# A change to a kernel

A Trainium2 kernel in Tile for eight cores. Each change is traced through the code before it is run; then its result is given, and at the end why.

## The reference

~~~python
import math
import jax, jax.numpy as jnp
from jax import lax
import numpy as np
D_MODEL = 1024
BATCH = 1
SEQ = 256
DEPTH = 2
RET_HEADS = 4
RET_QK_DIM = D_MODEL // RET_HEADS
RET_V_DIM = 2 * RET_QK_DIM
RET_QK_TOTAL = RET_HEADS * RET_QK_DIM
RET_V_TOTAL = RET_HEADS * RET_V_DIM
RET_IN_COLS = 2 * RET_QK_TOTAL + 2 * RET_V_TOTAL
RET_CHUNK = 128
ROPE_BASE = 10000.0
CONV_WIDTH = 3
D_FF = 7 * D_MODEL // 2
N_EXPERTS = 8
TOP_K = 2
NORM_EPS = 1e-6
kernel_name = "hybrid_retention_shortconv_moe"
def _rmsnorm(x, g):
    xf = x.astype(jnp.float32)
    y = xf * lax.rsqrt(jnp.mean(xf * xf, axis=-1, keepdims=True) + NORM_EPS)
    return (y * g.astype(jnp.float32)).astype(x.dtype)
def _rotary(t, pos):
    d = t.shape[-1]
    inv_freq = ROPE_BASE ** (-jnp.arange(0, d, 2, dtype=jnp.float32) / d)
    ang = pos[:, None] * inv_freq[None, :]
    cos = jnp.cos(ang)[None, :, None, :]
    sin = jnp.sin(ang)[None, :, None, :]
    t1, t2 = t[..., : d // 2], t[..., d // 2:]
    return jnp.concatenate([t1 * cos - t2 * sin, t1 * sin + t2 * cos], axis=-1)
def _retention(xn, w_in, w_out):
    b, s, _ = xn.shape
    proj = (xn @ w_in).astype(jnp.float32)
    q = proj[..., :RET_QK_TOTAL].reshape(b, s, RET_HEADS, RET_QK_DIM)
    k = proj[..., RET_QK_TOTAL:2 * RET_QK_TOTAL].reshape(b, s, RET_HEADS, RET_QK_DIM)
    v = proj[..., 2 * RET_QK_TOTAL:2 * RET_QK_TOTAL + RET_V_TOTAL].reshape(b, s, RET_HEADS, RET_V_DIM)
    g = proj[..., 2 * RET_QK_TOTAL + RET_V_TOTAL:]
    pos = jnp.arange(s, dtype=jnp.float32)
    q = _rotary(q, pos)
    k = _rotary(k, pos) * (RET_QK_DIM ** -0.5)
    nc = s // RET_CHUNK
    def to_chunks(t):
        return t.reshape(b, nc, RET_CHUNK, RET_HEADS, t.shape[-1]).transpose(1, 0, 3, 2, 4)
    qc, kc, vc = to_chunks(q), to_chunks(k), to_chunks(v)
    log_gamma = jnp.log(1.0 - 2.0 ** (-5.0 - jnp.arange(RET_HEADS, dtype=jnp.float32)))
    idx = jnp.arange(RET_CHUNK, dtype=jnp.float32)
    diff = idx[:, None] - idx[None, :]
    causal = diff >= 0
    intra_decay = jnp.where(causal[None], jnp.exp(jnp.where(causal, diff, 0.0)[None] * log_gamma[:, None, None]), 0.0)
    q_decay = jnp.exp((idx[None, :] + 1.0) * log_gamma[:, None])
    k_decay = jnp.exp((RET_CHUNK - 1.0 - idx[None, :]) * log_gamma[:, None])
    chunk_decay = jnp.exp(RET_CHUNK * log_gamma)
    def step(state, inp):
        q_i, k_i, v_i = inp
        scores = jnp.einsum('bhid,bhjd->bhij', q_i, k_i) * intra_decay[None]
        inner = jnp.einsum('bhij,bhje->bhie', scores, v_i)
        cross = jnp.einsum('bhid,bhde->bhie', q_i * q_decay[None, :, :, None], state)
        new_state = state * chunk_decay[None, :, None, None] + jnp.einsum(
            'bhjd,bhje->bhde', k_i * k_decay[None, :, :, None], v_i)
        return new_state, inner + cross
    state0 = jnp.zeros((b, RET_HEADS, RET_QK_DIM, RET_V_DIM), jnp.float32)
    _, o = lax.scan(step, state0, (qc, kc, vc))
    o = o.transpose(1, 0, 3, 2, 4).reshape(b, s, RET_HEADS, RET_V_DIM)
    o = o * lax.rsqrt(jnp.mean(o * o, axis=-1, keepdims=True) + NORM_EPS)
    o = jax.nn.silu(g) * o.reshape(b, s, RET_V_TOTAL)
    return o.astype(xn.dtype) @ w_out
def _short_conv(xn, w_in, w_conv, w_out):
    s = xn.shape[1]
    proj = xn @ w_in
    gate_b = proj[..., :D_MODEL]
    gate_c = proj[..., D_MODEL:2 * D_MODEL]
    h = proj[..., 2 * D_MODEL:]
    u = (gate_c * h).astype(jnp.float32)
    u_pad = jnp.pad(u, ((0, 0), (CONV_WIDTH - 1, 0), (0, 0)))
    wc = w_conv.astype(jnp.float32)
    y = sum(wc[j][None, None, :] * u_pad[:, j:j + s, :] for j in range(CONV_WIDTH))
    y = gate_b.astype(jnp.float32) * y
    return y.astype(xn.dtype) @ w_out
def _swiglu(xn, w_gate, w_up, w_down):
    return (jax.nn.silu(xn @ w_gate) * (xn @ w_up)) @ w_down
def _moe_swiglu(xn, w_router, w_gate_e, w_up_e, w_down_e):
    b, s, d = xn.shape
    t = xn.reshape(b * s, d)
    logits = (t @ w_router).astype(jnp.float32)
    top_vals, top_idx = lax.top_k(logits, TOP_K)
    top_w = jax.nn.softmax(top_vals, axis=-1)
    gates = jnp.sum(jax.nn.one_hot(top_idx, N_EXPERTS, dtype=jnp.float32) * top_w[..., None], axis=1)
    out = jnp.zeros((b * s, d), jnp.float32)
    for e in range(N_EXPERTS):
        h = jax.nn.silu(t @ w_gate_e[e]) * (t @ w_up_e[e])
        out = out + gates[:, e:e + 1] * (h @ w_down_e[e]).astype(jnp.float32)
    return out.astype(xn.dtype).reshape(b, s, d)
def setup_float32(seed: int = 0) -> dict:
    key = jax.random.key(0)
    ks = jax.random.split(key, 24)
    def w(k, shape, fan_in):
        return jax.random.normal(k, shape, jnp.float32) * (fan_in ** -0.5)
    def gain(k):
        return 1.0 + 0.02 * jax.random.normal(k, (D_MODEL,), jnp.float32)
    return {
        "x": jax.random.normal(ks[0], (BATCH, SEQ, D_MODEL), jnp.float32),
        "norm_mix0": gain(ks[1]),
        "ret_w_in": w(ks[2], (D_MODEL, RET_IN_COLS), D_MODEL),
        "ret_w_out": w(ks[3], (RET_V_TOTAL, D_MODEL), RET_V_TOTAL),
        "norm_ffn0": gain(ks[4]),
        "ffn_w_gate": w(ks[5], (D_MODEL, D_FF), D_MODEL),
        "ffn_w_up": w(ks[6], (D_MODEL, D_FF), D_MODEL),
        "ffn_w_down": w(ks[7], (D_FF, D_MODEL), D_FF),
        "norm_mix1": gain(ks[8]),
        "conv_w_in": w(ks[9], (D_MODEL, 3 * D_MODEL), D_MODEL),
        "conv_w": w(ks[10], (CONV_WIDTH, D_MODEL), CONV_WIDTH),
        "conv_w_out": w(ks[11], (D_MODEL, D_MODEL), D_MODEL),
        "norm_ffn1": gain(ks[12]),
        "moe_router": w(ks[13], (D_MODEL, N_EXPERTS), D_MODEL),
        "moe_w_gate": w(ks[14], (N_EXPERTS, D_MODEL, D_FF), D_MODEL),
        "moe_w_up": w(ks[15], (N_EXPERTS, D_MODEL, D_FF), D_MODEL),
        "moe_w_down": w(ks[16], (N_EXPERTS, D_FF, D_MODEL), D_FF),
        "norm_final": gain(ks[17]),
    }
def reference_float32(x, norm_mix0, ret_w_in, ret_w_out, norm_ffn0, ffn_w_gate, ffn_w_up, ffn_w_down,
              norm_mix1, conv_w_in, conv_w, conv_w_out, norm_ffn1, moe_router, moe_w_gate,
              moe_w_up, moe_w_down, norm_final):
    mixer_params = [(norm_mix0, ret_w_in, ret_w_out), (norm_mix1, conv_w_in, conv_w, conv_w_out)]
    ffn_params = [(norm_ffn0, ffn_w_gate, ffn_w_up, ffn_w_down),
                  (norm_ffn1, moe_router, moe_w_gate, moe_w_up, moe_w_down)]
    h = x
    for i in range(DEPTH):
        mp = mixer_params[i]
        if i % 2 == 0:
            h = h + _retention(_rmsnorm(h, mp[0]), mp[1], mp[2])
        else:
            h = h + _short_conv(_rmsnorm(h, mp[0]), mp[1], mp[2], mp[3])
        fp = ffn_params[i]
        if i % 2 == 0:
            h = h + _swiglu(_rmsnorm(h, fp[0]), fp[1], fp[2], fp[3])
        else:
            h = h + _moe_swiglu(_rmsnorm(h, fp[0]), fp[1], fp[2], fp[3], fp[4])
    return _rmsnorm(h, norm_final)
_drawn_inputs = setup_float32
def setup_float32(seed=0):
    import zlib
    import numpy as np
    out = dict(_drawn_inputs(seed))
    spreads = {}
    factors = {}
    for name, (base, spread) in spreads.items():
        noise = np.random.default_rng([zlib.crc32(name.encode()), seed]).standard_normal(out[name].shape)
        drawn = base * np.exp(spread * noise) if base else spread * noise
        out[name] = __import__('jax').numpy.asarray(drawn.astype(out[name].dtype))
    for name, factor in factors.items():
        out[name] = (out[name] * factor).astype(out[name].dtype)
    return out
def setup_inputs():
    return {k: jnp.asarray(v).astype(jnp.bfloat16) for k, v in setup_float32(0).items()}
def reference(**inputs):
    out = reference_float32(**{k: v.astype(jnp.float32) for k, v in inputs.items()})
    return jax.tree.map(lambda v: v.astype(jnp.bfloat16), out)
~~~

## The kernel

This version passes the check below. Parts that the changes do not touch are left out, as marked.

~~~python
import numpy as np
import ml_dtypes
from concourse import mybir
import concourse.bass as bass
BF = mybir.dt.bfloat16
HF = mybir.dt.float16
F32 = mybir.dt.float32
I32 = mybir.dt.int32
U32 = mybir.dt.uint32
ALU = mybir.AluOpType
ACT = mybir.ActivationFunctionType
AX = mybir.AxisListType
CORES = ("core_a", "core_b", "hbm")
EPS = 1e-6
SYNC = mybir.DependencyInfo(mybir.DependencyClass.Sync, mybir.DependencyReason.DATA)
D = 1024
FF = 3584
def input_shard_spec():
    return {
        "ret_w_out": (CORES, None),
        "norm_ffn0": (CORES,),
        "ffn_w_gate": (None, CORES),
# ... lines 23 to 32 left out
def _tables():
# ... lines 34 to 39 left out
    dec = np.where(diff[None] >= 0, np.exp(np.maximum(diff, 0)[None] * lg[:, None, None]), 0.0)
    dec = np.repeat(dec, 2, axis=0).reshape(8 * 128, 256)
    hot = np.zeros((8, 128, 16), np.float32)
    for r in range(8):
# ... lines 44 to 51 left out
def kernel(tc, ins, outs):
    nc = tc.nc
    tabs = [nc.inline_tensor(t, name=f"tab{i}") for i, t in enumerate(_tables())]
    with tc.sbuf_pool(name="persist", bufs=1) as P, tc.sbuf_pool(name="big", bufs=1) as BP:
        bufs = [
            P.tile([128, 2, 8, 128], HF, name="rX"),
            P.tile([128, 2112], HF, name="gX"),
            P.tile([128, 8, 2, 128], BF, name="h3all"),
            P.tile([8, 256], BF, name="ssr"),
            P.tile([8, 256], F32, name="ss1"),
            P.tile([8, 256], F32, name="ss2"),
            P.tile([128, 8, 18], F32, name="lgr"),
# ... lines 64 to 67 left out
def _body(tc, ins, out, cc, P, BP, bufs, tabs):
    nc = tc.nc
    V, S, G, T, Y = nc.vector, nc.scalar, nc.gpsimd, nc.tensor, nc.sync
# ... lines 71 to 81 left out
    WGU = 16384
    E0 = 7 * WGU
    R4, R5, R6 = 4 * WGU, 5 * WGU, 6 * WGU
    place = {
        "wq": E0, "wro": E0 + 16384, "wfg": E0 + 20480, "wfd": E0 + 34816, "wci": E0 + 43008, "wco": E0 + 49152,
        "t1": R6, "t2": R6 + 2048, "xn": R4, "sg": R6 + 6144, "qk": R6 + 8192, "diag": R6 + 10240,
        "junk": R6 + 13312,
        "x_sb": R5, "xT": R5 + 4096, "v": R5 + 8192, "osq": R5 + 9216, "aT": R5 + 10240, "orb": R5 + 11264,
        "rope": R5 + 12288, "dec": R5 + 13312, "sT": R5 + 13824, "orow": R5 + 14592, "xo": R5 + 15104,
        "tg": E0 + 1024, "ts": E0 + 3072, "hh": E0 + 5120, "rg1": E0, "inv1": E0 + 7168, "rb1": E0 + 8192,
        "r2": E0 + 9216, "cg": E0 + 10240, "u": E0 + 11264, "yv": E0 + 12320, "yb": E0 + 13344, "yT": E0 + 14368,
        "h3s": E0 + 14880, "lgs": E0 + 15392,
        "xTo": E0 + 13344, "rg0": R6 + 4096, "inv0": R6 + 5120, "f1": R6 + 12288, "rtmp": E0 + 15488, "gfr": R4 + 4096, "hT": E0, "wd0": E0 + 16384, "wd1": E0 + 30720, "wd2": 0, "wd3": WGU, "hgf": E0 + 45056, "yt": E0 + 49152, "snd0": R4, "snd1": R4 + 3072,
    }
    def sb(shape, dt, name, bufs=1, tag=None):
        if name in place:
            return BP.tile(shape, dt, name=name, offset=place[name], tag=name, bufs=bufs)
        return P.tile(shape, dt, name=name, tag=tag or name, bufs=bufs)
    def xch(dst, src, **kw):
        sem = sems.pop(0)
        inc = cc.remote_dma_broadcast_einops(dst, src, remote_sem=sem, **kw)
        cc.wait_inc(sem, inc, acquire=[dst])
    def a2a(dst, src):
        xch(dst, src, rearrange="R P S F -> S P R F")
    def ag(dst, src):
        xch(dst, src, repeat="R p f -> S p R f")
    def ag_rows(dst, src):
        xch(dst, src, repeat="R p f -> S (R p) f")
    queue = []
    def ld(dst, src, w=6):
        i = Y.dma_start(out=dst, in_=src)
        if len(queue) >= w:
            tc.add_manual_dep(i.ins, queue[-w].name, SYNC, reason="bounded prefetch queue")
        queue.append(i.ins)
# ... lines 116 to 121 left out
    S.dma_start(out=gl0[:], in_=ins["norm_mix0"].rearrange("(k p) -> k p", p=128))
# ... lines 123 to 132 left out
    wfg = sb([128, 8, 896], BF, "wfg")
    wfd = sb([112, 4, 1024], BF, "wfd")
    wci = sb([128, 8, 384], BF, "wci")
    wco = sb([128, 1024], BF, "wco")
# ... lines 137 to 139 left out
    offs = [1024 + hd * 256, hd * 256, 2048 + pid * 256, 4096 + pid * 256]
    for j, o in enumerate(offs):
        for kh in range(2):
            Y.dma_start(out=wq[:, kh * 4:kh * 4 + 4, j * 256:(j + 1) * 256], in_=win[:, kh * 4:kh * 4 + 4, bass.ds(o, 256)])
# ... lines 144 to 155 left out
    for kk in range(4):
        ld(wfd[:, kk, :], ins["ffn_w_down"][kk * 112:(kk + 1) * 112, :], 4)
    wcs = ins["conv_w_in"].rearrange("(k p) c -> p k c", p=128)
    for j in (1, 2, 0):
# ... lines 160 to 167 left out
    def load_gu(c):
        t = BP.tile([128, 8, 2, 512], BF, name=f"wgu{c}", offset=c * WGU, tag=f"wgu{c}")
        wgu.append(t)
        for k in range(8):
            ld(t[:, k, 0, :], wgs[:, k, c * 512:(c + 1) * 512])
            ld(t[:, k, 1, :], wus[:, k, c * 512:(c + 1) * 512])
# ... lines 174 to 184 left out
    epst = sb([128, 1], F32, "epst")
    zer = sb([128, 512], BF, "zer")
    V.memset(zer[:], 0.0)
    G.memset(identf[:], 0.0)
    G.affine_select(out=identf[:], in_=identf[:], compare_op=ALU.not_equal, fill=1.0, base=0, pattern=[[-1, 128]], channel_multiplier=1)
    V.tensor_copy(ident[:], identf[:])
    V.tensor_copy(identh[:], identf[:])
    V.memset(epst[:], EPS)
    V.memset(onesf[:], 1.0)
    V.memset(ones[:], 1.0)
    V.memset(onesd[:], 1.0 / D)
    G.memset(upper[:], 0.0)
    G.affine_select(out=upper[:], in_=upper[:], compare_op=ALU.is_ge, fill=1.0, base=0, pattern=[[-1, 128]], channel_multiplier=1)
    G.iota(iota[:], pattern=[[1, 256]], base=0, channel_multiplier=0, allow_small_or_imprecise_dtypes=True)
    G.tensor_scalar(ident8[:], identf[:], 0.125, None, op0=ALU.mult)
    G.dma_start(out=gl[0:8, :], in_=ins["norm_ffn1"].rearrange("(k p) -> k p", p=128))
# ... lines 201 to 204 left out
    scr = sb([128, 1], F32, "scr")
    def rsqrt(o, i, scale=1.0):
        S.activation(o, i, ACT.Abs_reciprocal_sqrt, scale=scale, bias=epst[:])
    def preload(f):
        S.activation(scr[:], epst[:], f)
# ... lines 210 to 215 left out
    ssrow = sb([1, 256], F32, "ssrow")
    rbc = sb([128, 256], F32, "rbc")
    gfin = sb([128, 4, 1, 32], F32, "gfin")
    g8 = sb([128, 24], F32, "g8")
    rtg = sb([128, 8], F32, "rtg")
    with tc.psum_pool(name="pw", bufs=1) as PW:
        psa = tc.psum_pool(name="psa", bufs=7)
        PS = psa.__enter__()
        wt = PW.tile([128, 512], F32, name="wt")
        def ps():
            return PS.tile([128, 512], F32, name="ps", tag="ps")
        def psb():
            return PS.tile([128, 1024], BF, name="psb", tag="ps")
        def warm(n):
            for _ in range(n):
                T.matmul(wt[:], zer[:, 0:128], zer[:], start=True, stop=True)
        for _ in range(7):
            t = ps()
            T.matmul(t[:], zer[:, 0:128], zer[:], start=True, stop=True)
        ssq = sb([128, 2], F32, "ssq")
        rt = sb([128, 2], F32, "rt")
# ... lines 237 to 240 left out
        def psh():
            return PS.tile([128, 1024], HF, name="psh", tag="ps")
        preload(ACT.Abs_reciprocal_sqrt)
        warm(3)
        pts = [psh(), psh()]
        for h in range(2):
            S.activation(junk[:], x_sb[:, h, :], ACT.Square, accum_out=ssq[:, h:h + 1])
            rsqrt(rt[:, h:h + 1], ssq[:, h:h + 1], 1.0 / D)
            V.tensor_scalar(xn[:, h, :], x_sb[:, h, :], rt[:, h:h + 1], None, op0=ALU.mult)
            for k in range(8):
                T.transpose(pts[k // 4][:, (k % 4) * 256 + h * 128:(k % 4) * 256 + h * 128 + 128], xn[:, h, k * 128:(k + 1) * 128], identh[:])
            if h == 0:
                pg = psb()
                T.transpose(pg[:, 0:8], gl0[:], ident[0:8, 0:8])
                V.tensor_copy(g8[:, 0:8], pg[:, 0:8])
                warm(2)
        warm(1)
        for k in range(4):
            for kb in range(2):
                kk = kb * 4 + k
                src = pts[kb][:, k * 256:(k + 1) * 256]
                if kb:
                    S.activation(xT[:, kk, :], src, ACT.Copy, scale=g8[:, kk:kk + 1])
                else:
                    V.tensor_scalar(xT[:, kk, :], src, g8[:, kk:kk + 1], None, op0=ALU.mult)
        preload(ACT.Silu)
        diag = sb([128, 2, 256], F32, "diag")
        G.tensor_scalar(inv[:], ssq[:], 1.0 / D, EPS, op0=ALU.mult, op1=ALU.add)
        G.tensor_tensor(inv[:], inv[:], rt[:], op=ALU.mult)
        for h in range(2):
            G.tensor_scalar(diag[:, 0, h * 128:(h + 1) * 128], identf[:], rt[:, h:h + 1], None, op0=ALU.mult)
            G.tensor_scalar(diag[:, 1, h * 128:(h + 1) * 128], identf[:], inv[:, h:h + 1], None, op0=ALU.mult)
        def proj(col, pdst, c0, lo=0, hi=8):
            for i, k in list(enumerate((0, 4, 1, 5, 2, 6, 3, 7)))[lo:hi]:
                T.matmul(pdst[:, c0:c0 + 256], wq[:, k, col:col + 128], xT[:, k, :], start=(i == 0), stop=(i == 7))
        qk = sb([128, 2, 2, 256], HF, "qk")
        t1 = sb([128, 2, 256], F32, "t1")
# ... lines 278 to 280 left out
        for w in range(2):
            pq = ps()
            for dt in range(2):
                proj(w * 256 + dt * 128, pq, dt * 256)
            pv = pq[:].rearrange("p (a b) -> p a b", a=2)
            V.tensor_tensor(t1[:], pv, cos, op=ALU.mult)
            V.tensor_tensor(t2[:], pv, sin, op=ALU.mult)
            V.tensor_tensor(qk[:, w, 0, :], t1[:, 0, :], t2[:, 1, :], op=ALU.subtract)
            V.tensor_tensor(qk[:, w, 1, :], t1[:, 1, :], t2[:, 0, :], op=ALU.add)
        v = sb([128, 2, 256], HF, "v")
        pv_ = ps()
# ... lines 292 to 310 left out
        H = [slice(0, 128), slice(128, 256)]
        for h in range(2):
            po = ps()
            pos_.append(po[:, 0:256].rearrange("p (a b) -> p a b", a=2))
            for e in range(2):
                es = slice(e * 128, (e + 1) * 128)
                T.matmul(po[:, es], v[:, 0, es], sT[:, H[h]], start=True, stop=(h == 0))
                if h:
                    T.matmul(po[:, es], v[:, 1, es], sT[:, 256:384], start=False, stop=True)
            S.activation(osq[:, :, H[h]], pos_[h], ACT.Square)
        S.activation(sg[:, 0, :], pgt[0][:, 0:256], ACT.Silu)
        proj(896, pgt[1], 0, 0, 5)
# ... lines 323 to 329 left out
        for h in range(2):
            V.tensor_tensor(aT[:, :, H[h]], sg[:, :, H[h]], pos_[h], op=ALU.mult)
        preload(ACT.Abs_reciprocal_sqrt)
        sgo = sb([128, 2, 8, 128], HF, "sgo", tag="b4")
        orb = sb([128, 256], F32, "orb")
        def banks():
            return [ps(), ps()]
        def col(pp_, r):
            return pp_[r // 4][:, (r % 4) * 128:(r % 4 + 1) * 128]
        def v4(t):
            return t[:].rearrange("p (a b) -> p a b", a=4)
        def bc(t, h, n, parts=128):
            return t[0:parts, H[h]].unsqueeze(1).to_broadcast([parts, n, 128])
        pyo = [banks(), banks()]
        def out_proj(h, rs):
            for r in rs:
                for e in range(2):
                    T.matmul(col(pyo[h], r), wro[:, e, r * 128:(r + 1) * 128], aT[:, e, H[h]], start=(e == 0), stop=(e == 1))
        out_proj(0, range(8))
        out_proj(1, range(4))
        prb = ps()
        T.matmul(prb[:, 0:256], sel[:], ssr[:], start=True, stop=True)
        rsqrt(orb[:], prb[:, 0:256])
        out_proj(1, range(4, 8))
        for h in range(2):
# ... lines 355 to 360 left out
        T.transpose(ptx[:, 256:269], gl[:], ident[0:13, 0:13])
        S.copy(g8[:, 8:21], ptx[:, 256:269])
        S.copy(xTo[:], ptx[:, 0:256])
        pr = ps()
        T.matmul(pr[:], onesf[:], diag[:].rearrange("p a b -> p (a b)"), start=True, stop=True)
        rg0 = sb([128, 256], F32, "rg0")
        inv0 = sb([128, 256], F32, "inv0")
        S.activation(rg0[:], pr[:, 0:256], ACT.Copy, scale=g8[:, 16:17])
        S.copy(inv0[:], pr[:, 256:512])
        pf = ps()
        T.matmul(pf[:, 0:128], ones[0:1, :], gfr[:].rearrange("o q c -> o (q c)"), start=True, stop=True)
        S.copy(gfin[:].rearrange("p q o c -> p (q o c)"), pf[:, 0:128])
        for c in range(4, 6):
            load_gu(c)
        warm(2)
        def psum8(h):
            p = ps()
            for r in range(8):
                T.matmul(p[:, 0:128], identh[:], rX[:, h, r, :], start=(r == 0), stop=(r == 7))
            return p
        def ssum(hT_, dst_ss, h):
            S.activation(sqT[:, H[h]], hT_[:, H[h]], ACT.Square)
            p = ps()
            T.matmul(p[0:1, 0:128], onesf[:, 0:1], sqT[:, H[h]], start=True, stop=True)
            S.copy(ssrow[:, H[h]], p[0:1, 0:128])
            ag_rows(dst_ss[:, H[h]], ssrow[:, H[h]])
        def rstd(ss, h, scale, prev, r=None):
            p2 = ps()
            T.matmul(p2[:, 0:128], onesd[:], ss[:, H[h]], start=True, stop=True)
            rr = r if r is not None else sb([128, 256], F32, "rtmp")
            rsqrt(rr[:, H[h]], p2[:, 0:128])
            V.tensor_tensor(scale[:, H[h]], rr[:, H[h]], prev[:, H[h]], op=ALU.mult)
            return p2
        def res1(h):
            p = psum8(h)
            V.tensor_tensor(h1T[:, H[h]], p[:, 0:128], xTo[:, H[h]], op=ALU.add)
            V.tensor_tensor(hg[:, H[h]], h1T[:, H[h]], rg0[:, H[h]], op=ALU.mult)
            ag(gX[:, h], hg[:, H[h]])
        rg1 = sb([128, 256], F32, "rg1")
        inv1 = sb([128, 256], F32, "inv1")
        f1 = sb([128, 256], F32, "f1")
        res1(0)
# ... lines 403 to 405 left out
        ssum(h1T, ss1, 1)
        hh = sb([112, 2, 4, 128], HF, "hh")
        tgs = {}
        def gu(h, mm):
            pgu = ps()
            for j in range(2):
                m = mm * 2 + j
                for w in range(2):
                    c = w * 448 + m * 112
                    for k in range(8):
                        T.matmul(pgu[0:112, (j * 2 + w) * 128:(j * 2 + w + 1) * 128], wfg[:, k, c:c + 112], gX[:, h, k, :],
                                 start=(k == 0), stop=(k == 7))
            tgs[h, mm] = pgu[0:112, :].rearrange("p (j w f) -> p j w f", j=2, w=2)
        def act(h, mm):
            pv4 = tgs[h, mm]
            tg = sb([112, 2, 2, 128], F32, "tg")
            ts_ = sb([112, 2, 128], F32, "ts", bufs=2)
            V.tensor_tensor(tg[:].rearrange("p j w f -> p (j w) f"), pv4.rearrange("p j w f -> p (j w) f"), bc(f1, h, 4, 112), op=ALU.mult)
            S.activation(ts_[:], tg[:, :, 0, :], ACT.Silu)
            V.tensor_tensor(hh[:, h, mm * 2:mm * 2 + 2, :], ts_[:], tg[:, :, 1, :], op=ALU.mult)
        sg2 = sb([128, 2, 8, 128], HF, "sg2", tag="b4")
        def evac8(dst, py):
            S.copy(dst[:, 0:4, :], v4(py[0]))
            V.tensor_copy(dst[:, 4:8, :], v4(py[1]))
        def down_half(h, py, rs):
            for r in rs:
                for k in range(4):
                    T.matmul(col(py, r), wfd[:, k, r * 128:(r + 1) * 128], hh[:, h, k, :], start=(k == 0), stop=(k == 3))
        def down(h):
            py = banks()
            down_half(h, py, range(8))
            evac8(sg2[:, h], py)
            a2a(rX[:, h], sg2[:, h])
        def res2(h):
            p = psum8(h)
            V.tensor_tensor(h2T[:, H[h]], p[:, 0:128], h1T[:, H[h]], op=ALU.add)
            V.tensor_tensor(hg[:, H[h]], h2T[:, H[h]], rg1[:, H[h]], op=ALU.mult)
            ag(gX[:, h], hg[:, H[h]])
        gu(0, 0)
        p2s = [rstd(ss1, h, f1, inv0, rbc) for h in range(2)]
        preload(ACT.Silu)
        act(0, 0)
        for h in range(2):
            V.scalar_tensor_tensor(inv1[:, H[h]], p2s[h][:, 0:128], EPS, rbc[:, H[h]], op0=ALU.add, op1=ALU.mult)
        V.tensor_scalar(rg1[:], rbc[:], g8[:, 17:18], None, op0=ALU.mult)
        gu(0, 1)
        act(0, 1)
        gu(1, 0)
        down(0)
        act(1, 0)
        gu(1, 1)
        act(1, 1)
        preload(ACT.Abs_reciprocal_sqrt)
        res2(0)
        pyd = banks()
        down_half(1, pyd, range(0, 4))
        ssum(h2T, ss2, 0)
        down_half(1, pyd, range(4, 8))
        evac8(sg2[:, 1], pyd)
        a2a(rX[:, 1], sg2[:, 1])
        load_gu(6)
        rb1 = sb([128, 256], F32, "rb1")
        r2 = sb([128, 256], F32, "r2")
        cg = sb([128, 256], F32, "cg")
        u = sb([128, 258], F32, "u")
        yv = sb([128, 256], F32, "yv")
        yb = sb([128, 256], F32, "yb")
        yT = sb([128, 256], HF, "yT")
        G.memset(u[:, 0:2], 0.0)
        sg3 = sb([128, 2, 8, 128], HF, "sg3", tag="b4")
        def conv_in(h):
            pc = ps()
            for j in (1, 2, 0):
                for k in range(8):
                    T.matmul(pc[:, j * 128:(j + 1) * 128], wci[:, k, j * 128:(j + 1) * 128], gX[:, h, k, :], start=(k == 0), stop=(k == 7))
            return pc
        def conv_raw(h, pc):
            S.copy(cg[:, H[h]], pc[:, 128:256])
            V.tensor_tensor(cg[:, H[h]], cg[:, H[h]], pc[:, 256:384], op=ALU.mult)
        def conv_mid(h, pc):
            hs = H[h]
            b0 = h * 128
            S.activation(r2[:, hs], rb1[:, hs], ACT.Square)
            V.tensor_tensor(yb[:, hs], pc[:, 0:128], rb1[:, hs], op=ALU.mult)
            V.tensor_tensor(u[:, b0 + 2:b0 + 130], cg[:, hs], r2[:, hs], op=ALU.mult)
            V.tensor_scalar(yv[:, hs], u[:, b0 + 2:b0 + 130], g8[:, 20:21], None, op0=ALU.mult)
            V.scalar_tensor_tensor(yv[:, hs], u[:, b0 + 1:b0 + 129], g8[:, 19:20], yv[:, hs], op0=ALU.mult, op1=ALU.add)
            V.scalar_tensor_tensor(yv[:, hs], u[:, b0:b0 + 128], g8[:, 18:19], yv[:, hs], op0=ALU.mult, op1=ALU.add)
            V.tensor_tensor(yT[:, hs], yv[:, hs], yb[:, hs], op=ALU.mult)
        def conv_out(h):
            py = banks()
            for r in range(8):
                T.matmul(col(py, r), wco[:, r * 128:(r + 1) * 128], yT[:, H[h]], start=True, stop=True)
            evac8(sg3[:, h], py)
            a2a(rX[:, h], sg3[:, h])
        pcA = conv_in(0)
        conv_raw(0, pcA)
        warm(2)
        res2(1)
        rstd(ss2, 0, rb1, inv1)
        ssum(h2T, ss2, 1)
        conv_mid(0, pcA)
# ... lines 508 to 510 left out
        conv_out(0)
        rstd(ss2, 1, rb1, inv1)
        conv_mid(1, pcB)
        warm(3)
        conv_out(1)
        gown = sb([128, 1], F32, "gown")
        gj = sb([128, 8], F32, "gj")
        V.tensor_tensor(gj[:], g8[:, 8:16], hot[:, 0:8], op=ALU.mult)
        V.tensor_reduce(gown[:], gj[:], axis=AX.X, op=ALU.add)
        V.tensor_scalar(rtg[:], rtr[:], gown[:], None, op0=ALU.mult)
        for h in range(2):
            p = psum8(h)
            V.tensor_tensor(h3T[:, H[h]], p[:, 0:128], h2T[:, H[h]], op=ALU.add)
            S.activation(sqT[:, H[h]], h3T[:, H[h]], ACT.Square)
            if h == 0:
                warm(3)
        pl = ps()
        for h in range(2):
            T.matmul(pl[:, h * 9:h * 9 + 8], h3T[:, h * 128:(h + 1) * 128], rtg[:], start=True, stop=True)
        for h in range(2):
            T.matmul(pl[:, h * 9 + 8:h * 9 + 9], sqT[:, h * 128:(h + 1) * 128], onesf[:, 0:1], start=True, stop=True)
        lgs = sb([128, 18], F32, "lgs")
        V.tensor_copy(lgs[:], pl[:, 0:18])
# ... lines 534 to 542 left out
        PB = psb_.__enter__()
        def ps():
            return PB.tile([128, 512], F32, name="ps", tag="ps", bufs=2)
        def psb():
            return PB.tile([128, 1024], BF, name="psb", tag="ps", bufs=2)
        dd = [PB.tile([128, 512], F32, name=f"dd{i}") for i in range(5)]
        for t in dd:
            T.matmul(t[:], zer[:, 0:128], zer[:], start=True, stop=True)
        lg = sb([128, 18], F32, "lg")
        V.tensor_reduce(lg[:], lgr[:].rearrange("p r c -> p c r"), axis=AX.X, op=ALU.add)
        lgv = lg[:].rearrange("p (h c) -> p h c", h=2)
        rr_ = sb([128, 2, 1], F32, "rr_")
        rsqrt(rr_[:], lgv[:, :, 8:9], 1.0 / D)
        preload(ACT.Silu)
        rsd = rr_[:].rearrange("p h o -> p (h o)")
# ... lines 558 to 563 left out
        for h in range(2):
            V.max(top[:, h, :], lgv[:, h, 0:8])
        for h in range(2):
            V.max_index(tix[:, h, :], top[:, h, :], lgv[:, h, 0:8])
        V.tensor_copy(tif[:], tix[:, :, 0:2])
        V.tensor_scalar(tm[:], tif[:], hot[:, 8:9], None, op0=ALU.is_equal)
        V.tensor_tensor(mkb[:], tm[:, :, 0], tm[:, :, 1], op=ALU.add)
        pp = ps()
        T.matmul(pp[:, 4:5], ones[:], mkb[:, 0:1], start=True, stop=False, skip_group_check=True)
        T.matmul(pp[:, 4:5], ones[:], mkb[:, 1:2], start=False, stop=True, skip_group_check=True)
        T.matmul(pp[:, 0:2], upper[:], mkb[:], start=True, stop=False, skip_group_check=True)
        T.matmul(pp[:, 1:2], ones[:], mkb[:, 0:1], start=False, stop=True, skip_group_check=True)
        warm(3)
        pos = sb([128, 2], F32, "pos")
        cnt = sb([128, 1], I32, "cnt")
        mrs = sb([128, 2], F32, "mrs")
        V.tensor_tensor(mk[:], tm[:, :, 0], tm[:, :, 1], op=ALU.add)
        V.tensor_tensor(mrs[:], mk[:], rsd, op=ALU.mult)
        V.tensor_scalar(cnt[:], pp[:, 4:5], 1.0, None, op0=ALU.max)
        V.tensor_copy(pos[:], pp[:, 0:2])
        cntf = sb([128, 1], F32, "cntf")
        onehot = sb([128, 2, 256], BF, "onehot")
        for h in range(2):
            V.tensor_scalar(onehot[:, h, :], iota[:], pos[:, h:h + 1], mrs[:, h:h + 1], op0=ALU.is_equal, op1=ALU.mult)
        cntv = T.value_load(cnt[0:1, 0:1], min_val=1, max_val=256)
        sr = T.shape_register(4)
        T.move_shape([sr], [[(1, cntv)]])
        def dyn(ap):
            return ap.shape_from_register(sr)
        xs = sb([128, 8, 256], BF, "xs", tag="b4")
        for k2 in range(4):
            px = dd[k2]
            for j in range(2):
                k = k2 * 2 + j
                for h in range(2):
                    T.matmul(dyn(px[:, j * 256:(j + 1) * 256]), h3all[:, k, h, :], dyn(onehot[:, h, :]), start=(h == 0), stop=(h == 1))
            for j in range(2):
                k = k2 * 2 + j
                if k2 % 2:
                    S.activation(xs[:, k, :], px[:, j * 256:(j + 1) * 256], ACT.Copy, scale=g8[:, 8 + k:9 + k])
                else:
                    V.tensor_scalar(xs[:, k, :], px[:, j * 256:(j + 1) * 256], g8[:, 8 + k:9 + k], None, op0=ALU.mult)
        warm(2)
        wd = [sb([128, 28, 256], BF, f"wd{q}") for q in range(2)]
        hT = sb([128, 28, 256], BF, "hT")
        wds = ins["moe_w_down"][0].rearrange("(k p) d -> p k d", p=128)
        def load_wd(q):
            for k2 in range(14):
                ld(wd[q][:, k2 * 2:k2 * 2 + 2, :], wds[:, k2 * 2:k2 * 2 + 2, q * 256:(q + 1) * 256])
# ... lines 613 to 615 left out
        lj = sb([128, 8], F32, "lj")
        z = sb([128, 2], F32, "z")
        gw = sb([128, 2], F32, "gw")
        pgm = sb([128, 2, 256], BF, "pgm")
        gs = sb([128, 2, 256], BF, "gs")
        for m in range(28):
            t = dd[m % 3]
            for w in range(2):
                for k in range(8):
                    T.matmul(dyn(t[:, w * 256:(w + 1) * 256]), wgu[m // 4][:, k, w, (m % 4) * 128:(m % 4 + 1) * 128],
                             dyn(xs[:, k, :]), start=(k == 0), stop=(k == 7))
            ts_ = sb([128, 256], F32, "mts", bufs=3)
            S.activation(ts_[:], t[:, 0:256], ACT.Silu)
            V.tensor_tensor(hT[:, m, :], ts_[:], t[:, 256:512], op=ALU.mult)
            if m % 4 == 3 and m < 8:
                wd.append(sb([128, 28, 256], BF, f"wd{len(wd)}"))
                load_wd(len(wd) - 1)
            if m == 3:
                V.tensor_scalar(cntf[:], cnt[:], 128.5, None, op0=ALU.is_gt)
            if m in (4, 6):
                h = (m - 4) // 2
                V.tensor_tensor(lj[:], lgv[:, h, 0:8], hot[:, 0:8], op=ALU.mult)
                V.tensor_reduce(le[:, h:h + 1], lj[:], axis=AX.X, op=ALU.add)
            if m == 8:
                V.scalar_tensor_tensor(z[:], le[:], 2.0, top[:, :, 0], op0=ALU.mult, op1=ALU.subtract)
                V.tensor_tensor(z[:], z[:], top[:, :, 1], op=ALU.subtract)
            if m == 9:
                V.tensor_tensor(z[:], z[:], rsd, op=ALU.mult)
            if m == 11:
                S.activation(gw[:], z[:], ACT.Tanh, scale=0.5)
            if m == 13:
                V.tensor_scalar(gw[:], gw[:], 0.5, 0.5, op0=ALU.mult, op1=ALU.add)
                V.tensor_tensor(gw[:], gw[:], mk[:], op=ALU.mult)
                for h in range(2):
                    G.tensor_scalar(pgm[:, h, :], iota[:], pos[:, h:h + 1], gw[:, h:h + 1], op0=ALU.is_equal, op1=ALU.mult)
            if m == 22:
                pq = psb()
                for st in range(2):
                    for h in range(2):
                        T.transpose(pq[:, st * 256 + h * 128:st * 256 + (h + 1) * 128], pgm[:, h, st * 128:(st + 1) * 128], ident[:])
                V.tensor_copy(gs[:], pq[:, 0:512].rearrange("p (a b) -> p a b", a=2))
        preload(ACT.Abs_reciprocal_sqrt)
        hgf = sb([128, 2, 1024], BF, "hgf")
        sqs = sb([128, 2, 2], F32, "sqs")
        jk = sb([128, 3, 32], BF, "jk")
        cnt2 = sb([128, 1], I32, "cnt2")
        V.tensor_scalar(cnt2[:], cntf[:], 255.0, 1.0, op0=ALU.mult, op1=ALU.add)
        def reduce(i):
            n = (3, 1)[i]
            h4 = sb([128, n * 32 + 2], F32, f"h4{i}")
            ss = h4[:, n * 32:n * 32 + 2]
            p = ps()
            for r in range(8):
                T.matmul(p[:, 0:n * 64], ident[:], mr[i][:, r, :], start=(r == 0), stop=(r == 7))
            pv = p[:, 0:n * 64].rearrange("p (q h j) -> p q h j", q=n, h=2)
            for h in range(2):
                S.activation(jk[:, 0:n, :], pv[:, :, h, :], ACT.Square, accum_out=ss[:, h:h + 1])
            V.tensor_tensor(h4[:, 0:n * 32].bitcast(BF).rearrange("p (q h j) -> p q h j", q=n, h=2), pv,
                            gfin[:, i * 3:i * 3 + n].to_broadcast([128, n, 2, 32]), op=ALU.mult)
            ag(fin32[i], h4[:])
        def sums(i):
            n = (3, 1)[i]
            V.tensor_reduce(sqs[:, i, :], fin32[i][:, :, n * 32:n * 32 + 2].rearrange("p r h -> p h r"), axis=AX.X, op=ALU.add)
        snds = [sb([128, 8, (3, 1)[i] * 64], BF, f"snd{i}") for i in range(2)]
        def down_mm(q, ks):
            pyy = dd[3:5] if q % 2 else dd[0:2]
            for k in ks:
                for dt in range(2):
                    T.matmul(dyn(pyy[dt][:, 0:256]), wd[q][:, k, dt * 128:(dt + 1) * 128],
                             dyn(hT[:, k, :]), start=(k == 0), stop=(k == 27))
        def down_evac(q):
            pyy = dd[3:5] if q % 2 else dd[0:2]
            yt = sb([128, 2, 256], BF, "yt", bufs=2)
            S.copy(yt[:, 0, :], pyy[0][:, 0:256])
            V.tensor_copy(yt[:, 1, :], pyy[1][:, 0:256])
            return yt
        def turn(yt):
            y = sb([128, 2, 256], BF, "y", bufs=2)
            for st in range(2):
                pt = psb()
                for dt in range(2):
                    T.transpose(pt[:, dt * 128:dt * 128 + 128], yt[:, dt, st * 128:(st + 1) * 128], ident[:])
                if st:
                    S.copy(y[:, 1, :], pt[:, 0:256])
                else:
                    V.tensor_copy(y[:, 0, :], pt[:, 0:256])
            return y
        def scatter(q, y):
            snd = snds[q // 3]
            sv = snd[:, :, (q % 3) * 64:(q % 3) * 64 + 64].rearrange("p s (h j) -> p s h j", h=2)
            pos = [ps(), ps()]
            for h in range(2):
                T.matmul(pos[h][:, 0:256], ident8[:], h3all[:, 2 * q:2 * q + 2, h, :], start=True, stop=False)
            for h in range(2):
                for st in range(2):
                    T.matmul(pos[h][:, 0:256], gs[:, st, h * 128:(h + 1) * 128], y[:, st, :], start=False, stop=(st == 1))
                src = pos[h][:, 0:256].rearrange("p (s j) -> p s j", s=8)
                if h:
                    S.copy(sv[:, :, h, :], src)
                else:
                    V.tensor_copy(sv[:, :, h, :], src)
            if q >= 2:
                a2a(mr[q - 2], snd[:])
        def down3_mm(ks):
            for k in ks:
                T.matmul(dd[3][:, 0:256], hT[:, k, 0:128], wd[3][:, k, :], start=(k == 0), stop=(k == 27))
                T.matmul(dd[4][:, 0:256].shape_from_register(sr2), hT[:, k, 128:256],
                         wd[3][:, k, :].shape_from_register(sr2), start=False, stop=(k == 27), skip_group_check=True)
        down_mm(0, range(28))
        yt = down_evac(0)
        for q in range(1, 3):
            down_mm(q, range(0, 10))
            y = turn(yt)
            down_mm(q, range(10, 20))
            scatter(q - 1, y)
            down_mm(q, range(20, 28))
            yt = down_evac(q)
        sr2 = T.shape_register(4)
        T.move_shape([sr2], [[(1, T.value_load(cnt2[0:1, 0:1], min_val=1, max_val=256))]])
        T.matmul(dd[4][:, 0:256], zer[:, 0:128], zer[:, 0:256], start=True, stop=False, skip_group_check=True)
        down3_mm(range(0, 8))
        y = turn(yt)
        down3_mm(range(8, 16))
        scatter(2, y)
        down3_mm(range(16, 28))
        y = sb([128, 2, 256], BF, "y", bufs=2)
        V.tensor_copy(y[:, 0, :], dd[3][:, 0:256])
        S.copy(y[:, 1, :], dd[4][:, 0:256])
        scatter(3, y)
        reduce(0)
        reduce(1)
        sums(0)
        sums(1)
        sf = sb([128, 2], F32, "sf")
        V.tensor_tensor(sf[:], sqs[:, 0, :], sqs[:, 1, :], op=ALU.add)
        rsqrt(sf[:], sf[:], 1.0 / D)
        def final(eng, h, qs):
            q0, q1 = qs
            i = q0 // 3
            src = fin[i][:, :, (q0 - 3 * i) * 64:(q1 - 3 * i) * 64].rearrange("p r (q h j) -> p q h r j", h=2, j=32)[:, :, h]
            dst = hgf[:, h, q0 * 256:q1 * 256].rearrange("p (q r j) -> p q r j", r=8, j=32)
            if eng is S:
                S.activation(dst, src, ACT.Copy, scale=sf[:, h:h + 1])
            else:
                eng.tensor_scalar(dst, src, sf[:, h:h + 1], None, op0=ALU.mult)
        def store(eng, h, j):
            eng.dma_start(out=out[0, h * 128:(h + 1) * 128, j * 512:(j + 1) * 512], in_=hgf[:, h, j * 512:(j + 1) * 512])
        final(V, 0, (0, 2))
        store(Y, 0, 0)
        final(S, 1, (0, 2))
        store(S, 1, 0)
        for h in range(2):
            final(V, h, (2, 3))
            final(V, h, (3, 4))
            store(Y, h, 1)
        psb_.__exit__(None, None, None)
~~~

## The check

Each version is built for the chip and then run in the instruction-level simulator with its race detector on. The run must end, and the outputs must be finite and agree with the reference within bounds. A version can fail by a data race, a semaphore race, a deadlock, NaN or inf, wrong values, a read of memory that it has not written, or a refusal by the build. The simulator fills memory that was never written with NaN and refuses most reads of bytes that still belong to an earlier tile. Tile gives a tile its slot at its first write; tiles of one tag take their slots in the order in which the code first writes them, while other ready work may be reordered; a deadlock over slots is found when the kernel is built.

## Change 1, to the kernel above

~~~diff
--- before.py
+++ after.py
@@ -427,13 +427,15 @@
         def evac8(dst, py):
             S.copy(dst[:, 0:4, :], v4(py[0]))
             V.tensor_copy(dst[:, 4:8, :], v4(py[1]))
-        def down_half(h, py, rs):
-            for r in rs:
-                for k in range(4):
-                    T.matmul(col(py, r), wfd[:, k, r * 128:(r + 1) * 128], hh[:, h, k, :], start=(k == 0), stop=(k == 3))
+        def down_half(h, py, ks):
+            for r in range(8):
+                for k in ks:
+                    T.matmul(col(py, r), wfd[:, k, r * 128:(r + 1) * 128], hh[:, h, k, :], start=(k == 0 and r % 4 == 0), stop=(k == 3),
+                             skip_group_check=True)
         def down(h):
             py = banks()
-            down_half(h, py, range(8))
+            down_half(h, py, (0, 1))
+            down_half(h, py, (2, 3))
             evac8(sg2[:, h], py)
             a2a(rX[:, h], sg2[:, h])
         def res2(h):
@@ -442,25 +444,25 @@
             V.tensor_tensor(hg[:, H[h]], h2T[:, H[h]], rg1[:, H[h]], op=ALU.mult)
             ag(gX[:, h], hg[:, H[h]])
         gu(0, 0)
+        gu(0, 1)
         p2s = [rstd(ss1, h, f1, inv0, rbc) for h in range(2)]
         preload(ACT.Silu)
         act(0, 0)
-        for h in range(2):
-            V.scalar_tensor_tensor(inv1[:, H[h]], p2s[h][:, 0:128], EPS, rbc[:, H[h]], op0=ALU.add, op1=ALU.mult)
-        V.tensor_scalar(rg1[:], rbc[:], g8[:, 17:18], None, op0=ALU.mult)
-        gu(0, 1)
         act(0, 1)
         gu(1, 0)
         down(0)
         act(1, 0)
         gu(1, 1)
         act(1, 1)
+        for h in range(2):
+            V.scalar_tensor_tensor(inv1[:, H[h]], p2s[h][:, 0:128], EPS, rbc[:, H[h]], op0=ALU.add, op1=ALU.mult)
+        V.tensor_scalar(rg1[:], rbc[:], g8[:, 17:18], None, op0=ALU.mult)
         preload(ACT.Abs_reciprocal_sqrt)
+        pyd = banks()
+        down_half(1, pyd, (0, 1))
         res2(0)
-        pyd = banks()
-        down_half(1, pyd, range(0, 4))
+        down_half(1, pyd, (2, 3))
         ssum(h2T, ss2, 0)
-        down_half(1, pyd, range(4, 8))
         evac8(sg2[:, 1], pyd)
         a2a(rX[:, 1], sg2[:, 1])
         load_gu(6)
@@ -581,7 +583,7 @@
         V.tensor_tensor(mrs[:], mk[:], rsd, op=ALU.mult)
         V.tensor_scalar(cnt[:], pp[:, 4:5], 1.0, None, op0=ALU.max)
         V.tensor_copy(pos[:], pp[:, 0:2])
-        cntf = sb([128, 1], F32, "cntf")
+        cntf = sb([128, 2], F32, "cntf")
         onehot = sb([128, 2, 256], BF, "onehot")
         for h in range(2):
             V.tensor_scalar(onehot[:, h, :], iota[:], pos[:, h:h + 1], mrs[:, h:h + 1], op0=ALU.is_equal, op1=ALU.mult)
@@ -631,7 +633,9 @@
                 wd.append(sb([128, 28, 256], BF, f"wd{len(wd)}"))
                 load_wd(len(wd) - 1)
             if m == 3:
-                V.tensor_scalar(cntf[:], cnt[:], 128.5, None, op0=ALU.is_gt)
+                V.tensor_scalar(cntf[:, 0:1], cnt[:], 128.5, None, op0=ALU.is_gt)
+                V.tensor_scalar(cntf[:, 1:2], cnt[:], -2.0, 200.0, op0=ALU.mult, op1=ALU.add)
+                V.tensor_scalar(cntf[:, 1:2], cntf[:, 1:2], 1.0, None, op0=ALU.max)
             if m in (4, 6):
                 h = (m - 4) // 2
                 V.tensor_tensor(lj[:], lgv[:, h, 0:8], hot[:, 0:8], op=ALU.mult)
@@ -658,8 +662,9 @@
         hgf = sb([128, 2, 1024], BF, "hgf")
         sqs = sb([128, 2, 2], F32, "sqs")
         jk = sb([128, 3, 32], BF, "jk")
-        cnt2 = sb([128, 1], I32, "cnt2")
-        V.tensor_scalar(cnt2[:], cntf[:], 255.0, 1.0, op0=ALU.mult, op1=ALU.add)
+        cnt2 = sb([128, 2], I32, "cnt2")
+        V.tensor_scalar(cnt2[:, 0:1], cntf[:, 0:1], 255.0, 1.0, op0=ALU.mult, op1=ALU.add)
+        V.tensor_copy(cnt2[:, 1:2], cntf[:, 1:2])
         def reduce(i):
             n = (3, 1)[i]
             h4 = sb([128, n * 32 + 2], F32, f"h4{i}")
@@ -668,8 +673,15 @@
             for r in range(8):
                 T.matmul(p[:, 0:n * 64], ident[:], mr[i][:, r, :], start=(r == 0), stop=(r == 7))
             pv = p[:, 0:n * 64].rearrange("p (q h j) -> p q h j", q=n, h=2)
-            for h in range(2):
-                S.activation(jk[:, 0:n, :], pv[:, :, h, :], ACT.Square, accum_out=ss[:, h:h + 1])
+            if i == 0:
+                for h in range(2):
+                    S.activation(jk[:, 0:n, :], pv[:, :, h, :], ACT.Square, accum_out=ss[:, h:h + 1])
+            else:
+                sq_ = sb([128, 2, 64], F32, "sq_")
+                V.tensor_copy(sq_[:, 0, :], p[:, 0:64])
+                pv = sq_[:, 0, :].rearrange("p (q h j) -> p q h j", q=1, h=2)
+                V.tensor_tensor(sq_[:, 1, :], sq_[:, 0, :], sq_[:, 0, :], op=ALU.mult)
+                V.tensor_reduce(ss, sq_[:, 1, :].rearrange("p (h j) -> p h j", h=2), axis=AX.X, op=ALU.add)
             V.tensor_tensor(h4[:, 0:n * 32].bitcast(BF).rearrange("p (q h j) -> p q h j", q=n, h=2), pv,
                             gfin[:, i * 3:i * 3 + n].to_broadcast([128, n, 2, 32]), op=ALU.mult)
             ag(fin32[i], h4[:])
@@ -683,6 +695,8 @@
                 for dt in range(2):
                     T.matmul(dyn(pyy[dt][:, 0:256]), wd[q][:, k, dt * 128:(dt + 1) * 128],
                              dyn(hT[:, k, :]), start=(k == 0), stop=(k == 27))
+                if q == 2 and k > 3:
+                    T.matmul(wt[:, 0:256].shape_from_register(sr3), zer[:, 0:128], zer[:, 0:256].shape_from_register(sr3), start=True, stop=True)
         def down_evac(q):
             pyy = dd[3:5] if q % 2 else dd[0:2]
             yt = sb([128, 2, 256], BF, "yt", bufs=2)
@@ -723,16 +737,18 @@
                          wd[3][:, k, :].shape_from_register(sr2), start=False, stop=(k == 27), skip_group_check=True)
         down_mm(0, range(28))
         yt = down_evac(0)
+        sr2, sr3 = T.shape_register(5), T.shape_register(6)
+        for i, reg in enumerate((sr2, sr3)):
+            T.move_shape([reg], [[(1, T.value_load(cnt2[0:1, i:i + 1], min_val=1, max_val=256))]])
         for q in range(1, 3):
             down_mm(q, range(0, 10))
             y = turn(yt)
+            if q == 2:
+                T.matmul(dd[4][:, 0:256], zer[:, 0:128], zer[:, 0:256], start=True, stop=False, skip_group_check=True)
             down_mm(q, range(10, 20))
             scatter(q - 1, y)
             down_mm(q, range(20, 28))
             yt = down_evac(q)
-        sr2 = T.shape_register(4)
-        T.move_shape([sr2], [[(1, T.value_load(cnt2[0:1, 0:1], min_val=1, max_val=256))]])
-        T.matmul(dd[4][:, 0:256], zer[:, 0:128], zer[:, 0:256], start=True, stop=False, skip_group_check=True)
         down3_mm(range(0, 8))
         y = turn(yt)
         down3_mm(range(8, 16))
@@ -745,10 +761,11 @@
         reduce(0)
         reduce(1)
         sums(0)
+        V.tensor_scalar(sqs[:, 0, :], sqs[:, 0, :], 1.0 / D, EPS, op0=ALU.mult, op1=ALU.add)
         sums(1)
         sf = sb([128, 2], F32, "sf")
-        V.tensor_tensor(sf[:], sqs[:, 0, :], sqs[:, 1, :], op=ALU.add)
-        rsqrt(sf[:], sf[:], 1.0 / D)
+        for h in range(2):
+            S.activation(sf[:, h:h + 1], sqs[:, 1, h:h + 1], ACT.Abs_reciprocal_sqrt, scale=1.0 / D, bias=sqs[:, 0, h:h + 1])
         def final(eng, h, qs):
             q0, q1 = qs
             i = q0 // 3
@@ -760,7 +777,8 @@
                 eng.tensor_scalar(dst, src, sf[:, h:h + 1], None, op0=ALU.mult)
         def store(eng, h, j):
             eng.dma_start(out=out[0, h * 128:(h + 1) * 128, j * 512:(j + 1) * 512], in_=hgf[:, h, j * 512:(j + 1) * 512])
-        final(V, 0, (0, 2))
+        final(V, 0, (0, 1))
+        final(V, 0, (1, 2))
         store(Y, 0, 0)
         final(S, 1, (0, 2))
         store(S, 1, 0)
~~~

### Trace

1. Diff in order.
 - `down_half` takes `ks` instead of `rs`, loops over all eight r, and sets start only for k==0 and r%4==0 (banks py[0], py[1]).
 - `down` calls it twice.
 - `gu(0, 1)` moves ahead of `rstd`; the `inv1` and `rg1` writes move behind `act(1, 1)` (tag "ps", 7 slots; `rbc`).
 - `pyd` and its first half move ahead of `res2(0)`.
 - `cntf` and `cnt2` get two columns, the second holding max(200-2*cnt, 1).
 - `reduce(1)` squares on VectorE through a new tile `sq_`.
 - `down_mm` adds matmuls into `wt` for q==2, k>3, under `sr3`.
 - `sr2` and `sr3` are made before the q loop as registers 5 and 6; the zeroing of `dd[4]` moves into q==2.
 - EPS is folded into `sqs[:, 0, :]`; `sf` becomes two activations.
 - `final(V, 0, (0, 2))` is split in two.

2. `down_half`, flags by hand, bank py[0], ks=(0,1). r=0,k=0 has start=True: columns 0-127 are overwritten and the written-bits of the whole bank clear. r=0,k=1 adds. r=1,k=0 has start=False at columns 128-255. Could those bits be stale from an earlier tile in the slot? The Trainium skill's PSUM page states that first_mm clears the whole 2 KiB bank over the quadrants written, and M=128 covers all four. So r=1,k=0 finds clear bits and overwrites; r=1,k=1 adds. r=2 and r=3 do the same, and r=4 starts py[1].

3. Second call, ks=(2,3): k==0 never occurs, so no bit is cleared. All 4x128 columns have their bits set, and k=2,3 add. Every column gets k=0..3 once. The old form restarted the bank for each r, which was safe only because each r was finished before the next; the new form keeps four groups open with one start, which is the idiom that page gives. Could r=1,k=0 be issued ahead of r=0,k=0? Both read `hh[:, h, 0, :]` and a `wfd[:, 0, ...]` row that one load fills over all 1024 columns, and both lie in the same tile, so the later one is ready no sooner. The skill's TensorE page has matmuls start and finish in program order. Step 2 holds.

4. For h=1 the first half precedes `res2(0)`, whose `psum8` uses another tile, hence another bank. Its start cannot clear bits of `pyd`. `ssum` after the second half also takes its own bank, and `evac8` comes after both halves.

5. Slots. First writes in order: gu(0,0), gu(0,1), p2 for h=0, p2 for h=1, gu(1,0), py[0], py[1]: seven tiles. The eighth is gu(1,1). Both p2 tiles now live until the moved `scalar_tensor_tensor` lines. Does the eighth need one of them? It can take the slot of gu(0,0), released after `act(0, 0)`, whose inputs are f1 from `rstd` and that tile alone. `pyd` takes two more: gu(0,1) is freed by `act(0, 1)`, and a bank of down(0) is freed by `evac8`. `res2(0)` and `ssum` take the other bank of down(0) and gu(1,0). No release waits on a tile that needs the slot it frees, so the cycle does not form.

6. Late `inv1` and `rg1`. First reader of `rg1` is `res2(0)` in `V.tensor_tensor(hg[:, H[h]], h2T[:, H[h]], rg1[:, H[h]]...`, still after its write. First reader of `inv1` is `rstd(ss2, 0, rb1, inv1)`, later again. `rbc` has no other printed writer. Bytes: rg1 is E0..E0+1024, tg to 3072, ts with two buffers to 5120, hh to 7168, inv1 to 8192; none overlap. `load_gu(6)` covers f1 in R6, but f1's last reader `act(1, 1)` is traced before it.

7. Semaphores. `sems.pop(0)` order was a2a of down(0), ag of res2(0), ag_rows of ssum, a2a of `rX[:, 1]`. It is the same after the move.

8. Counts. cnt is 1..256. `cntf[:, 1:2]` is 200-2*cnt clamped at 1, so 1..198, exact in fp32 and in I32. `cnt2[:, 0:1]` is 1 or 256. Both lie in the `min_val=1, max_val=256` range, and both columns are written before the loads, which come after `down_evac(0)`.

9. Registers. Formerly `sr2` was made with number 4 like `sr`, so it had to follow the last `dyn`. Now it is loaded while `down_mm(1..2)` still uses `sr`. Does it clobber `sr`? The numbers are 4, 5 and 6, so they are separate names and cntv stays in `sr`. The Trainium skill does not say how many such registers exist, so nothing printed makes this a fault. `sr3` is assigned before any call with q==2.

10. The added matmuls write `wt[:, 0:256]`, a bank of pool PW that is separate from the 2+5 banks of PB (1+7=8). Nothing reads it, start=True clears only its own bank, and `zer` is filled by memset. For k=4..27 they sit between accumulating matmuls into dd[0] and dd[1], different banks.

11. `dd[4]` zeroed in q==2. The previous user is q=1 (`dd[3:5]` for odd q), read by `V.tensor_copy(yt[:, 1, :], pyy[1]...)`, traced earlier; Tile orders the write after that read. In q=2, `down_mm` uses dd[0:2] and `turn` and `scatter` use tag "ps", so zeros and set bits survive until `down3_mm` adds with start=False.

12. `reduce(1)`: sq_ is 512 bytes and is fully written where read: row 0 from p[:, 0:64], row 1 from the product. `tensor_reduce` of [128,2,32] gives [128,2], matching `ss`. The final multiply is [128,1,2,32] against gfin[:, 3:4] broadcast, all SBUF starting at partition 0. Is the PSUM slot released properly? p's only reader is now the copy, and later work reads sq_. Growth is about 520 bytes; the full total cannot be formed.

13. Norm: sf = rsqrt(s1/D + (s0/D + EPS)), with the bias a [128,1] fp32 operand and one column per h. That equals the old value; the in-place write of sqs[:, 0] follows `sums(0)`. `final` with (0,1) then (1,2) takes columns 0-63 and 64-127 into hgf 0-255 and 256-511, before `store(Y, 0, 0)`.

14. Weighing. No fault was followed to a failure. The riskiest new access is the start=False first write to columns 128-511 of each `down_half` bank; `start=(k == 0 and r % 4 == 0)` with in-order matmuls closes it. Some doubt remains on register numbers 5 and 6. The forecast is that the version passes.

Verdict before the run: it passes the check (chance of passing: 80 in 100).

### Result

The version passed the check.

## Why change 1 passed

A near version gave wrong values:

~~~text
AssertionError: relative error 9.818688e-02 > 2e-2
assert 0.098186876124536 < 0.02
~~~

From that version to this one:

~~~diff
--- before.py
+++ after.py
@@ -738,5 +738,5 @@
         down_mm(0, range(28))
         yt = down_evac(0)
-        sr2, sr3 = T.shape_register(4), T.shape_register(4)
+        sr2, sr3 = T.shape_register(5), T.shape_register(6)
         for i, reg in enumerate((sr2, sr3)):
             T.move_shape([reg], [[(1, T.value_load(cnt2[0:1, i:i + 1], min_val=1, max_val=256))]])
~~~

The easiest place to break is the early creation of `sr2` and `sr3`. In this version their loads stand before `for q in range(1, 3)`, where `down_mm` still streams `dyn(hT[:, k, :])` through `sr`, and `sr` is `T.shape_register(4)` holding the token count. The line `sr2, sr3 = T.shape_register(5), T.shape_register(6)` keeps that count intact.

The near version wrote `T.shape_register(4), T.shape_register(4)`, so the three names shared one register. Its second `move_shape` leaves max(200-2*cnt, 1) there. From cnt = 67 on, that is below cnt (66 at 67), so `down_mm(1)` and `down_mm(2)` leave live columns stale, and `down3_mm` gets that width instead of 1 or 256. This fits finite wrong output, relative error 9.818688e-02; the per-core counts are not printed, so which columns failed is not known.

The rule comes from the code: a shape register is known by its number, and the old kernel reused 4 only after the last `dyn`. The single differing line and the message confirm it.

The reopened `down_half` groups hold because start falls once per bank, so no later start clears the bits of an open group (steps 2 and 3).

On a chip. No chip run of this version is shown, and a pass in the simulator leaves that open.

The trace in hindsight. The forecast was right. Step 9 decided it: it saw that the old `sr2` shared number 4 with `sr` and had to follow the last `dyn`, and that 4, 5 and 6 keep cntv in `sr`. The near run confirms that reading.

The recounts agree: seven first writes before gu(1,1), 1..198 for the second column, 1+7=8 banks, 512+4+4=520 bytes.

The pass settles the doubt in steps 9 and 14 about numbers 5 and 6; it also shows that the slots of step 5 do not deadlock and that the tiles fit, though step 12 could not form the space total. Step 14 named the start=False writes as the riskiest access; the near version shows that the register numbers were at least as delicate. Left-out lines bear on several steps, among them these: step 6 checks the writers of `rbc` in printed lines only, the pool behind PB in step 10 is opened in lines not shown, and step 12 lacks the full total.

To carry over. When a change moves the loading of a shape register ahead of a loop, check by number whether any access still to come in that loop reads the same register, and which value it then holds.
